# A change to a kernel

A Trainium2 kernel in raw Bass. Each change is traced through the code before it is run; then its result is given, and at the end why.

## The inputs

From the reference program:

~~~python
D_MODEL = 1024
BATCH = 1
SEQ = 256
DEPTH = 1
GRID_W = 64
CTX_LEN = 256
N_DA_HEADS = 4
DA_HEAD_DIM = 64
DA_V_DIM = 2 * DA_HEAD_DIM
QK_WIDTH = N_DA_HEADS * 2 * DA_HEAD_DIM
ATTN_WIDTH = N_DA_HEADS * DA_V_DIM
N_FOURIER_GROUPS = 4
FOURIER_GROUP_DIM = 128
FOURIER_WIDTH = N_FOURIER_GROUPS * FOURIER_GROUP_DIM
MIX_WIDTH = ATTN_WIDTH + FOURIER_WIDTH
IN_PROJ_WIDTH = 2 * QK_WIDTH + ATTN_WIDTH + FOURIER_WIDTH
ROPE_THETA = 10000.0
ROPE_AXIS_DIM = DA_HEAD_DIM // 2
Q_BLOCK = 128
N_GROUPS = 4
EXPERTS_PER_GROUP = 8
N_EXPERTS = N_GROUPS * EXPERTS_PER_GROUP
TOP_K = 2
D_EXPERT = 512
MOE_BLOCK = 128
N_MOD = 6
EPS = 1e-6
DEPTH_2 = 2
N_MIXERS = 4
D_FF = 2816
REL_BUCKETS = 32
REL_MAX_DIST = 2048
REL_HEADS = 8
A_HEADS = 8
A_HEAD_DIM = D_MODEL // A_HEADS
IDX_HEADS = 8
IDX_DIM = 64
TOPK_MAX = 256
A_SPLITS = (D_MODEL, 2 * D_MODEL, 3 * D_MODEL,
            3 * D_MODEL + IDX_HEADS * IDX_DIM,
            3 * D_MODEL + IDX_HEADS * IDX_DIM + IDX_DIM)
def setup_inputs(seed=0):
    out = dict(first_inputs(seed))
    for name, value in second_inputs(seed + 1).items():
        if name != "x":
            out[name + "_2"] = value
    return out
def setup_inputs(seed=0):
    import zlib
    import numpy as np
    out = dict(_drawn_inputs(seed))
    spreads = {}
    factors = {'g_mix_norm': 2.755,
     'lambda_q1': 3.524,
     'lambda_k1': 5.768,
     'g_subln': 3.322,
     'b_router_group': 5.204,
     'b_router_expert': 5.559,
     'b_b_in_2': 3.993,
     'b_ln_g_2': 3.439,
     'b_ln_b_2': 8.0,
     'g_ffn_norm': 3.057,
     'b_b_sp_2': 3.297}
    for name, (base, spread) in spreads.items():
        noise = np.random.default_rng([zlib.crc32(name.encode()), seed]).standard_normal(out[name].shape)
        drawn = base * np.exp(spread * noise) if base else spread * noise
        out[name] = __import__('jax').numpy.asarray(drawn.astype(out[name].dtype))
    for name, factor in factors.items():
        out[name] = (out[name] * factor).astype(out[name].dtype)
    return out
~~~

## The kernel

This version passes the check below. Parts that the changes do not touch are left out, as marked.

~~~python
import math
from contextlib import ExitStack
import numpy as np
import concourse.bass as bass
from concourse import mybir
ALU = mybir.AluOpType
ACT = mybir.ActivationFunctionType
F32 = mybir.dt.float32
F32R = mybir.dt.float32r
AX_X = mybir.AxisListType.X
P = 128
D = 1024
KT = D // P
T = 256
# ... lines 15 to 17 left out
UW = 256
# ... lines 19 to 21 left out
HEADS1, HD1 = 4, 64
NE, DE = 32, 512
SLOTS = 64
NP = NE // 2
EX_RING = 12
EX_UNIT = 2048
TAKES = SLOTS
FF = 2816
FFC = FF // UW
HEADS2 = 8
TOPK = 64
BH = 3072
BT = BH // P
BGROUPS = 8
LAMBDA_INIT = 0.8 - 0.6 * math.exp(-0.3 * 0)
FAR = -1.0e38
TAKEN = -3.0e38
ADA_GROUPS = 4
CONSTS = {}
_at = 0
# ... lines 42 to 48 stand in the diff
FIRST = CONSTS["ones"][1]
U_ADA1 = 0
U_IN = U_ADA1 + 8
U_ADA2 = U_IN + 8
U_OUT = U_ADA2 + 16
U_MOE = U_OUT + 4
U_F = [U_MOE]
U_A = U_F[0] + 3 * FFC
U_AOUT = U_A + 15
U_F.append(U_AOUT + 4)
U_F.append(U_F[1] + 3 * FFC)
U_B = U_F[2] + 3 * FFC
U_BOUT = U_B + 24
U_F.append(U_BOUT + 12)
C_F = [i * FFC for i in range(4)]
C_H = [0, FFC, 2 * FFC, 3 * FFC + 12]
C_HB = 3 * FFC
LOOP = 4
N_UNITS = U_F[3] + 3 * FFC
def gate_unit(u0, ch):
# ... lines 69 to 77 left out
def constants():
    c = np.zeros((P, NCONST), np.float64)
    def put(name, a):
        lo, _ = CONSTS[name]
        c[:a.shape[0], lo:lo + a.shape[1]] = a
    p = np.arange(P)
    put("ident", np.eye(P))
    put("ones", np.ones((P, P)))
    put("flip", np.eye(P)[::-1])
    rot = np.zeros((P, P))
# ... lines 88 to 92 left out
    put("rot", rot)
    tok = np.arange(T)
    inv = (np.float32(10000.0) ** (-np.arange(0, 32, 2, dtype=np.float32) / np.float32(32))).astype(np.float32)
    pos = np.stack([tok // 64, tok % 64]).astype(np.float32)
    ang = (pos[(p % 64) // 32] * inv[(p % 32) % 16][:, None]).astype(np.float32)
    put("cos", np.cos(ang.astype(np.float64)))
    put("sin", np.sin(ang.astype(np.float64)))
    n = np.outer(tok, tok) % T
    cn, sn = np.cos(2 * np.pi * n / T), np.sin(2 * np.pi * n / T)
    for t in range(TT):
        lo = CONSTS["dft_cos"][0] + t * T
        c[:, lo:lo + T] = cn[t * P:(t + 1) * P]
        lo = CONSTS["dft_sin"][0] + t * T
        c[:, lo:lo + T] = sn[t * P:(t + 1) * P]
    m = np.outer(p, p) % P
    put("dft_ccos", np.cos(2 * np.pi * m / P) / math.sqrt(T * P))
    put("dft_csin", -np.sin(2 * np.pi * m / P) / math.sqrt(T * P))
    for t in range(TT):
        lo = CONSTS["causal"][0] + t * T
        c[:, lo:lo + T] = np.where(tok[None, :] <= (t * P + p)[:, None], 0.0, FAR)
    dist = np.maximum(T - 1 - np.arange(512), 0)
    large = 16 + (np.log(np.maximum(dist, 1).astype(np.float32) / np.float32(16)) / np.float32(math.log(2048 / 16))
                  * np.float32(16)).astype(np.int32)
    bucket = np.where(dist < 16, dist, np.minimum(large, 31))
    put("buckets", (np.arange(32)[:, None] == bucket[None, :]).astype(np.float64))
    sel = np.zeros((P, 8))
    for g in range(ADA_GROUPS):
        sel[32 * g, 2 * g] = sel[32 * g + 1, 2 * g + 1] = 1.0
    put("sel", sel)
# ... lines 122 to 127 stand in the diff
          w_router_expert, b_router_expert, w_gate, w_up, w_down, g_final, norm_g_2, final_g_2,
          ffn_w_in_2, ffn_w_out_2, rel_table_2, a_w_in_2, a_w_out_2, b_w_in_2, b_b_in_2, b_ln_g_2,
          b_ln_b_2, b_w_sp_2, b_b_sp_2, b_w_out_2, consts, out):
    stack = ExitStack()
    with stack:
        def sb(name, shape, dt=F32):
            return stack.enter_context(nc.sbuf_tensor(name, shape, dt))
        def sem(name):
            return stack.enter_context(nc.semaphore(name))
        ring = sb("ring", [P, RING, KT * UW])
        xT = sb("xT", [P, KT, T])
        scr = sb("scr", [P, KT * T])
        hT = scr[:, :].rearrange("p (k t) -> p k t", k=KT)
        split_at = nc.sbuf_base
        w_hi, w_lo = sb("w_hi", [P, SPLIT, KT * UW], F32R), sb("w_lo", [P, SPLIT, KT * UW], F32R)
        h_at = nc.sbuf_base
        h_hi, h_lo = sb("h_hi", [P, KT, T], F32R), sb("h_lo", [P, KT, T], F32R)
        hid_at = nc.sbuf_base
        hid_hi, hid_lo = sb("hid_hi", [P, 2, 2, T], F32R), sb("hid_lo", [P, 2, 2, T], F32R)
        gated_at = nc.sbuf_base
        gated = sb("gated", [P, 6 * 512])
# ... lines 149 to 154 stand in the diff
        acc = stack.enter_context(nc.psum_tensor("acc", [P, KT, T], F32))
        wk = stack.enter_context(nc.psum_tensor("wk", [P, 4, 512], F32))
        accf = acc[:, :, :].rearrange("p k t -> p (k t)")
        def const(name):
            lo, hi = CONSTS[name]
            return con[:, lo:hi]
        sel = const("sel")
        ident, ones, rot, flip = const("ident"), const("ones"), const("rot"), const("flip")
        cosT, sinT = const("cos"), const("sin")
        dft_cos = const("dft_cos").rearrange("p (t n) -> p t n", t=TT)
        dft_sin = const("dft_sin").rearrange("p (t n) -> p t n", t=TT)
        dft_ccos, dft_csin = const("dft_ccos"), const("dft_csin")
        causal = const("causal").rearrange("p (t n) -> p t n", t=TT)
        buckets = const("buckets")
        groups = const("groups")
        before, slots = const("before"), const("slots")
        used = [0]
        def area(n, at=None):
            if at is None:
# ... lines 174 to 176 left out
            return arena[:, at:at + n]
# ... lines 178 to 211 left out
        std = sb("std", [P, T + TT])
# ... lines 213 to 230 left out
        sq_ready, ss_ready, std_ready = sem("sq_ready"), sem("ss_ready"), sem("std_ready")
# ... lines 232 to 241 left out
        sc_ps, max_ready, exp_ready, attn_ready = (sem("sc_ps"), sem("max_ready"), sem("exp_ready"),
                                                   sem("attn_ready"))
        at_ps, at_ready, pv_ps, pv_ready = sem("at_ps"), sem("at_ready"), sem("pv_ps"), sem("pv_ready")
        sub_sq, sub_ss, sub_std, sub_done = sem("sub_sq"), sem("sub_ss"), sem("sub_std"), sem("sub_done")
        resid_ready, bank_whole = sem("resid_ready"), sem("bank_whole")
        rt_ps, rt_sb, rt_max, rt_exp, rt_g = sem("rt_ps"), sem("rt_sb"), sem("rt_max"), sem("rt_exp"), sem("rt_g")
        gt_ps, gt_sb, gt_out, gates_in = sem("gt_ps"), sem("gt_sb"), sem("gt_out"), sem("gates_in")
        silu_ready, hidden_ready, tail_in = sem("silu_ready"), sem("hidden_ready"), sem("tail_in")
        h2_ps, h2_ready, rank_ps, rank_ready = sem("h2_ps"), sem("h2_ready"), sem("rank_ps"), sem("rank_ready")
        ex_in = [sem(f"ex_in{j}") for j in range(EX_RING)]
        ex_done, pick_ready = sem("ex_done"), sem("pick_ready")
        xg_ps, xg_ready = sem("xg_ps"), sem("xg_ready")
        ex_silu, ex_hidden, turned_ps, turned_ready = (sem("ex_silu"), sem("ex_hidden"), sem("turned_ps"),
                                                       sem("turned_ready"))
        y0_ps, y_ready = sem("y0_ps"), sem("y_ready")
        spread_ps, spread_ready, spread_done = sem("spread_ps"), sem("spread_ready"), sem("spread_done")
        fb_in, fb_up, fb_silu, fb_mul, fb_hidden, fb_down = (sem("fb_in"), sem("fb_up"), sem("fb_silu"),
                                                             sem("fb_mul"), sem("fb_hidden"), sem("fb_down"))
        bias_in = sem("bias_in")
        rel_used, mask_ready = sem("rel_used"), sem("mask_ready")
# ... lines 262 to 267 stand in the diff
        ln_mean, ln_var, ln_std, ln_ready = sem("ln_mean"), sem("ln_var"), sem("ln_std"), sem("ln_ready")
        first_closed = sem("first_closed")
        sp_ps, sp_done = sem("sp_ps"), sem("sp_done")
        fin_ps, fin_sb, out_done = sem("fin_ps"), sem("fin_sb"), sem("out_done")
        reldist_dram = nc.dram_tensor("reldist_dram", (HEADS2, 512), F32, kind="Internal").ap()
        gates_dram = nc.dram_tensor("gates_dram", (NE, T), F32, kind="Internal").ap()
        base1 = area(8192)
        x_rows, c_rows = base1[:, 0:2048], base1[:, 2048:4096]
        cT = base1[:, 4096:6144].rearrange("p (k t) -> p k t", k=KT)
        hcT = base1[:, 6144:8192].rearrange("p (k t) -> p k t", k=KT)
        x_rows = x_rows.rearrange("p (a d) -> p a d", a=TT)
        c_rows = c_rows.rearrange("p (a d) -> p a d", a=TT)
        prob = base1[:, 0:2048].rearrange("p (b m k) -> p b m k", b=2, m=2)
        attn = base1[:, 2048:3072].rearrange("p (b k) -> p b k", b=2)
        attnT = base1[:, 3072:5120].rearrange("p (b k t) -> p b k t", b=2, k=4)
        heads_o = base1[:, 5120:6144].rearrange("p (h t) -> p h t", h=4)
        dft_sb = base1[:, 6144:8192].rearrange("p (g a n) -> p g a n", g=4, a=2)
        mixT = area(2048).rearrange("p (k t) -> p k t", k=KT)
        raw = mixT
        qT = area(1024).rearrange("p (k t) -> p k t", k=4)
# ... lines 288 to 294 left out
        gates = arena[:, 0:NE * T].rearrange("p (e t) -> p e t", e=NE)
        lg = arena[:, 8192:8264].rearrange("p (t n) -> p t n", t=2)
        rt = arena[:, 8264:8264 + 512]
        gT = arena[:, 8800:9056]
        fb_w = arena[:, 11648:17792].rearrange("p (w n) -> p w n", w=3)
# ... lines 300 to 311 left out
        def ex_slot(j):
# ... lines 313 to 317 left out
            return arena[:, at:at + EX_UNIT]
# ... lines 319 to 324 left out
        flag = stack.enter_context(nc.sbuf_tensor("flag", [P, 1], mybir.dt.int32))
        used[0] = 0
        qA = area(2048).rearrange("p (k t) -> p k t", k=8)
        kA = area(2048).rearrange("p (k t) -> p k t", k=8)
        vA = area(2048).rearrange("p (k f) -> p k f", k=2)
        qiA = area(1024).rearrange("p (k t) -> p k t", k=4)
        kiA = area(256)
        wiA = area(16).rearrange("p (t h) -> p t h", t=2)
        bias = area(3072).rearrange("p (h j) -> p h j", h=8)
        score = area(512).rearrange("p (t k) -> p t k", t=2)
        amask = area(512).rearrange("p (t k) -> p t k", t=2)
        relb = area(1024).rearrange("p (b k) -> p b k", b=2)
        lgA = area(1024).rearrange("p (b t k) -> p b t k", b=2, t=2)
        prA = area(1024).rearrange("p (b t k) -> p b t k", b=2, t=2)
        ptA = area(1024).rearrange("p (b k t) -> p b k t", b=2, k=2)
        mixA = area(2048).rearrange("p (k t) -> p k t", k=8)
        top8 = area(16).rearrange("p (t k) -> p t k", t=2)
        stA = area(64)
        used[0] = 0
        uB = area(6144).rearrange("p (k t) -> p k t", k=BT)
        vB = area(6144).rearrange("p (t f) -> p t f", t=2)
        wspT = area(1024).rearrange("p (g t) -> p g t", g=8)
# ... lines 347 to 353 stand in the diff
        sil = gated[:, 0:1024].rearrange("p (b m t) -> p b m t", b=2, m=2)
        hid = gated[:, 1024:2048].rearrange("p (b m t) -> p b m t", b=2, m=2)
        spb = scr[:, 0:512].rearrange("p (j t k) -> p j t k", j=2, t=2)
        ropea = scr[:, 0:1024].rearrange("p (b k t) -> p b k t", b=2, k=2)
        ropeb = scr[:, 1024:2048].rearrange("p (b k t) -> p b k t", b=2, k=2)
        stdh, rstdh = gated[:, 0:1024], gated[:, 1024:2048]
        nmax, nbias, sums, rsum = (sm(16).rearrange("p (s m) -> p s m", m=2) for _ in range(4))
        reltab = sb("reltab", [32, HEADS2])
        reldist = gated[0:HEADS2, 0:512]
        rstd_ctx, std_ctx = gated[:, 1024:1024 + T], gated[:, 1280:1280 + T]
        mod_rows = gated[:, 2048:2560]
        rows2d = lambda v: v.rearrange("(r q) -> r q", q=P)
        ROWS = [(rows1[0:48, :], rows2d(b_ada[0])), (rows1[48:56, :], rows2d(g_mix_norm[0])),
                (rows1[56:64, :], rows2d(g_ffn_norm[0])), (rows1[64:72, :], rows2d(g_final)),
                (rows1[72:120, :], norm_g_2.rearrange("l n (r q) -> (l n r) q", q=P)),
                (rows1[120:128, :], rows2d(final_g_2)),
                (rows2[0:24, :], rows2d(b_b_in_2[0, 0:BH])), (rows2[24:48, :], rows2d(b_ln_g_2[0])),
                (rows2[48:72, :], rows2d(b_ln_b_2[0])), (rows2[72:73, :], g_subln),
                (rows3[0:1, :], lambda_q1), (rows3[1:2, :], lambda_q2),
# ... lines 373 to 382 left out
        ada_v = w_ada[0].rearrange("(k p) (b f) -> b k p f", p=P, f=KT * UW)
        in_v = w_in[0].rearrange("(k p) (u f) -> u p k f", p=P, f=UW)
        out_v = w_out[0].rearrange("(k p) (u f) -> u p k f", p=P, f=UW)
        gate_v = w_gate[0].rearrange("e (k p) (u f) -> u e p k f", p=P, f=UW)
        up_v = w_up[0].rearrange("e (k p) (u f) -> u e p k f", p=P, f=UW)
# ... lines 388 to 391 left out
        ffin_v = [ffn_w_in_2[i // 2, i % 2].rearrange("(k p) (u f) -> u p k f", p=P, f=UW) for i in range(4)]
        ffout_v = [ffn_w_out_2[i // 2, i % 2].rearrange("(u k p) f -> u p k f", p=P, k=2) for i in range(4)]
        aout_v = a_w_out_2[0].rearrange("(k p) (u f) -> u p k f", p=P, f=UW)
        ain_v = a_w_in_2[0].rearrange("(k p) f -> p k f", p=P)
        bin_v = b_w_in_2[0].rearrange("(k p) (u f) -> u p k f", p=P, f=UW)
        bout_v = b_w_out_2[0].rearrange("(u k p) f -> u p k f", p=P, k=2)
        A_UNITS = [3072, 3328, 3584] + [UW * u for u in range(12)]
        def slot_cols(u, w=UW):
# ... lines 400 to 402 left out
        fin = arena[:, 0:2048]
        sq2 = arena[:, 0:2048]
        std3, rstd3 = arena[:, 2048:2048 + T], arena[:, 2560:2560 + T]
        mix_hi = nc.alloc_sbuf_tensor_at("mix_hi", [P, KT, T], F32R, offset=gated_at)
        mix_lo = nc.alloc_sbuf_tensor_at("mix_lo", [P, KT, T], F32R, offset=hid_at)
        u_scaled_sb = nc.alloc_sbuf_tensor_at("u_scaled_sb", [P, 2, 2, T], F32, offset=hid_at)
        def halves(hi, v, w=UW, rows=False):
# ... lines 410 to 415 left out
        def split_high(v, i=None):
            if v >= split_of(N_UNITS):
                return
            u, n = unit_of(v), KT * (136 if v == TAIL else UW)
# ... lines 420 to 425 left out
            nc.scalar.activation(w_hi[:, v % SPLIT, 0:n], ring[:, u % RING, 0:n], ACT.Copy).then_inc(w_hi_ready, 1)
        def split_low(v, i=None, eng=nc.vector):
            if v >= split_of(N_UNITS):
                return
            u, n = unit_of(v), KT * (136 if v == TAIL else UW)
# ... lines 431 to 435 left out
        block = stack.enter_context(nc.Block())
# ... lines 437 to 447 left out
        def _(sp):
# ... lines 449 to 528 left out
            for a, lo in enumerate(A_UNITS):
# ... lines 530 to 535 left out
                else:
                    fetch(u, slot_cols(u), ain_v[:, :, lo:lo + UW])
# ... lines 538 to 554 left out
        def _(pe):
# ... lines 556 to 592 left out
            def first_rows3(dst, v, fresh):
                wh, wl = halves(w_hi, v), halves(w_lo, v)
                for t in range(TT):
                    r = slice(t * P, (t + 1) * P)
                    for k in range(KT):
                        if t == 0:
                            pe.wait_ge(h_hi_ready, fresh + k + 1)
                        mm(dst[:, t * UW:(t + 1) * UW], h_hi[:, k, r], wh[:, k, :], start=t == 0 and k == 0, stop=False,
                           skip_group_check=True)
                        mm(dst[:, t * UW:(t + 1) * UW], h_hi[:, k, r], wl[:, k, :], start=False, stop=False,
                           skip_group_check=True)
                for t in range(TT):
                    r = slice(t * P, (t + 1) * P)
                    for k in range(KT):
                        if t == 0:
                            pe.wait_ge(h_lo_ready, fresh + k + 1)
                        last = mm(dst[:, t * UW:(t + 1) * UW], h_lo[:, k, r], wh[:, k, :], start=False, stop=False,
                                  skip_group_check=True)
                return last
            def project_rows3(dst, v, close_row=None, closes=True):
                wh, wl = halves(w_hi, v), halves(w_lo, v)
                for t in range(TT):
                    r = slice(t * P, (t + 1) * P)
                    for k in range(KT):
                        last = triple(dst[:, t * UW:(t + 1) * UW], (h_hi[:, k, r], h_lo[:, k, r]),
# ... lines 618 to 627 left out
            def project_rows(dst, w, src):
                for t in range(TT):
                    for k in range(KT):
                        last = mm(dst[:, t * UW:(t + 1) * UW], src[:, k, t * P:(t + 1) * P], w[:, k, :],
# ... lines 632 to 699 left out
            pe.wait_ge(std_ready, 1)
# ... lines 701 to 730 left out
            for r in range(4):
                pe.wait_ge(grp_out, r + 1)
                if r == 0:
                    pe.wait_ge(std_ready, 2)
# ... lines 735 to 845 left out
            mm(wk[:, 3, 0:NE], before, chosen[0], start=True, stop=True)
            mm(wk[:, 3, NE:2 * NE], ones, chosen[0], start=True, stop=False)
            mm(wk[:, 3, NE:2 * NE], before, chosen[1], start=False, stop=True)
# ... lines 849 to 873 left out
            def expert_pair(p, i):
# ... lines 875 to 881 left out
                for s in range(4):
                    both_in(s)
                    for q in range(4):
                        k = 4 * (s % 2) + q
                        for j in range(2):
                            own = slice(j * SLOTS, (j + 1) * SLOTS)
# ... lines 888 to 900 left out
                for s in range(2):
                    both_in(4 + s)
                    for half in range(2):
                        for f in range(2):
                            for j in range(2):
                                own = slice(j * SLOTS, (j + 1) * SLOTS)
# ... lines 907 to 954 left out
            def swiglu(u0, c0, ch0, n, j_norm, before_last=None):
                fresh = KT * (j_norm + 1)
                def gate_up(u, ch, i):
                    for j in range(2):
# ... lines 959 to 964 left out
                        elif ch == 1 and i is None:
                            pe.wait_ge(std_ready, j_norm + 4)
# ... lines 967 to 1019 left out
            pe.wait_ge(std_ready, 5)
# ... lines 1021 to 1063 left out
                    last = mm(o, vA[:, k, h * P:(h + 1) * P], ptA[:, h % 2, k, :], start=(k == 0), stop=(k == 1))
                last.then_inc(apv_ps, 1)
            a_scores(0)
            a_scores(1)
            for h in range(HEADS2):
                if h + 2 < HEADS2:
                    a_scores(h + 2)
                a_turn(h)
                if h >= 1:
                    a_values(h - 1)
            a_values(HEADS2 - 1)
            pe.wait_ge(mix_lo_ready, 2 + HEADS2)
            for a in range(4):
                last = project3(accf[:, a * 512:(a + 1) * 512], split(U_AOUT + a), src=(mix_hi, mix_lo))
                last.then_inc(unit_done, 1)
            feed(1, 2)
            def turn_wsp():
                pe.wait_ge(wsp_masked, 1)
                for gr in range(BGROUPS):
                    last = nc.tensor.transpose(wkf[:, 4 + gr // 2, (gr % 2) * P:(gr % 2 + 1) * P], wsp[:, gr, :], ident)
# ... lines 1084 to 1090 stand in the diff
                v = split(U_B + a)
                if a == 0:
                    pe.wait_ge(wsp_ready, 1)
                first_banks.append(b)
                if a == 0:
                    return first_rows3(b, v, 5 * KT)
                return project_rows3(b, v, closes=False)
            for a in range(3):
                n = g[0]
                pe.wait_ge(grp_out, n - 3)
                open_rows(wk[:, n % 4, :], a).then_inc(unit_done, 1)
# ... lines 1102 to 1109 stand in the diff
                last.then_inc(first_closed, 1)
            for j in range(2):
                last = mm(accf[:, j * 512:(j + 1) * 512], ones,
                          wspT[:, 4 * j:4 * j + 4, :].rearrange("p g t -> p (g t)"), start=True, stop=True)
            last.then_inc(w1_ps, 1)
            for a in range(3, 12):
                v = split(U_B + a)
                group(lambda b: project_rows3(b, v, lambda b, t: close_row(b, t, a)), ends_unit=True)
            for a in range(12, 24):
                v = split(U_B + a)
                group(lambda b: project3(b, v), ends_unit=True)
            pe.wait_ge(ln_ready, 2)
            pe.wait_ge(grp_out, g[0])
            def spatial(q):
                if q >= 4:
                    pe.wait_ge(sp_done, q - 3)
                for j in range(2):
                    f = 2 * q + j
                    for t in range(TT):
                        last = mm(wk[:, q % 4, j * T + t * P:j * T + (t + 1) * P], vB[:, t, f * P:(f + 1) * P],
# ... lines 1130 to 1149 left out
        def _(act):
            chain = [0]
            def link(ins):
                chain[0] += 1
                ins.then_inc(act_step, 1)
                act.wait_ge(act_step, chain[0])
# ... lines 1156 to 1165 left out
            A(cols[:, 0:P], accf[:, 16:16 + P], ACT.Copy).then_inc(cols_ready, 1)
            A(cols[:, P + 16:P + NR2], accf[:, 16 + P:NR2 + P], ACT.Copy).then_inc(cols_ready, 1)
            A(lam_cols[0:64, :], accf[0:64, 256:260], ACT.Copy).then_inc(cols_ready, 1)
            def mod_row(b, done, bank):
# ... lines 1170 to 1172 left out
                A(mod_rows, accf[:, bank * 512:(bank + 1) * 512], ACT.Copy).then_inc(modrow_ready, 1)
# ... lines 1174 to 1178 left out
            def root(n, ps, dst=std):
                act.wait_ge(ss_ready, n + 1)
                A(dst[:, 0:T], ps, ACT.Sqrt, bias=eps_col, scale=1.0 / D).then_inc(std_ready, 1)
# ... lines 1182 to 1192 left out
            def fold(j, gcol, before=lambda c: None):
                for c in range(4):
                    before(c)
                    act.wait_ge(resid_ready, 4 * (j + 1) + c + 1)
                    for k in (2 * c, 2 * c + 1):
                        A(h_hi[:, k, :], xT[:, k, :], ACT.Copy, scale=gcol[:, k:k + 1]).then_inc(h_hi_ready, 1)
# ... lines 1199 to 1203 left out
            def fold_root(j, bank):
# ... lines 1205 to 1208 left out
                A(std[:, 0:n], wk[:, bank, 0:n], ACT.Sqrt, bias=eps_col if j else eps2_col, scale=1.0 / D).then_inc(std_ready, 1)
# ... lines 1210 to 1215 left out
            A(w_hi[:, 0, 0:KT * UW // 2], ring[:, U_IN % RING, 0:KT * UW // 2], ACT.Copy).then_inc(first_hi, 1)
# ... lines 1217 to 1223 left out
            A(w_hi[:, 0, KT * UW // 2:], ring[:, U_IN % RING, KT * UW // 2:], ACT.Copy).then_inc(w_hi_ready, 1)
# ... lines 1225 to 1237 left out
            def take(dst, unit=None, two=False, scale=1.0):
                b = bank(unit)
                A(dst, b.rearrange("p (k t) -> p k t", k=2) if two else b, ACT.Copy, scale=scale).then_inc(grp_out, 1)
# ... lines 1241 to 1244 left out
            for c in range(4):
                last = A(cT[:, 2 * c:2 * c + 2, :].rearrange("p k t -> p (k t)"), accf[:, c * 512:(c + 1) * 512], ACT.Copy)
# ... lines 1247 to 1259 left out
            A(reldist[:, :], accf[0:HEADS2, 512:1024], ACT.Copy).then_inc(reldist_sb, 1)
# ... lines 1261 to 1265 left out
            for j in range(2):
                take(vv[:, 2:4, j * UW:(j + 1) * UW], two=True)
                take(vv[:, 0:2, j * UW:(j + 1) * UW], U_IN + 4 + j, two=True)
                if j == 0:
                    split_high(7)
            for j in range(2):
                take(ff[:, :, j * UW:(j + 1) * UW], U_IN + 6 + j, two=True)
# ... lines 1273 to 1277 left out
            for pair in range(2):
                b = bank()
                A(half(mixT[:, 4 + 2 * pair:6 + 2 * pair, :]), b, ACT.Copy)
                A(half(h_hi[:, 4 + 2 * pair:6 + 2 * pair, :]), b, ACT.Copy).then_inc(grp_out, 1)
# ... lines 1282 to 1289 left out
            def turned(s):
# ... lines 1291 to 1294 left out
                A(attnT[:, h % 2, :, t * P:(t + 1) * P],
                  accf[:, 0:512].rearrange("p (k t) -> p k t", k=4),
                  ACT.Copy).then_inc(at_ready, 1)
            def head_out(h):
                act.wait_ge(pv_ps, h + 1)
                A(heads_o[:, h, :], accf[:, 1536 + (h % 2) * T:1536 + (h % 2 + 1) * T], ACT.Copy).then_inc(pv_ready, 1)
# ... lines 1301 to 1330 left out
            A(h_hi[:, 0:4, :], mixT[:, 0:4, :], ACT.Copy).then_inc(mix_hi_ready, 1)
# ... lines 1332 to 1336 left out
            A(lg, wk[:, 1, 0:128].rearrange("p (t n) -> p t n", t=2)[:, :, 0:36], ACT.Copy).then_inc(rt_sb, 1)
            act.wait_ge(h2_ps, 1)
            A(h2[:, 0, :, :], accf[:, 0:D].rearrange("p (q k) -> p k q", k=KT), ACT.Copy).then_inc(h2_ready, 1)
# ... lines 1340 to 1346 left out
            def gathered(p, i, half):
                n = 2 * p + half + 1
                act.wait_ge(xg_ps, n if i is None else i * 4 + n)
                A(xg[:, p % 2, 4 * half:4 * half + 4, :].rearrange("p k s -> p (k s)"), wk[:, 1, :],
                  ACT.Copy).then_inc(xg_ready, 1)
            def expert_pair(p, i):
# ... lines 1353 to 1360 left out
                A(y_rows[:, 0:512], wk[:, 2, :], ACT.Copy).then_inc(y_ready, 1)
# ... lines 1362 to 1368 left out
            with act.If(act.value_load(flag[0:1, 0:1], min_val=0, max_val=1)):
                act.wait_ge(gt_ps, 1)
                A(gT[0:NE, :], wk[0:NE, 2, 0:T], ACT.Copy).then_inc(gt_sb, 1)
# ... lines 1372 to 1374 left out
                for q in range(4):
                    act.dma_start(gates[:, 8 * q:8 * q + 8, :],
                                  gates_dram[8 * q:8 * q + 8, :].rearrange("(o e) t -> o e t", o=1)
                                  .to_broadcast([P, 8, T])).then_inc(gates_in, 16)
# ... lines 1379 to 1382 left out
            def swiglu(u0, c0, n, j_norm):
# ... lines 1384 to 1391 left out
                def high(ch, i):
                    act.wait_ge(hidden_ready, c0 + ch + 1 if i is None else i * LOOP + (c0 + ch + 1))
                    A(hid_hi[:, ch % 2, :, :], hid[:, ch % 2, :, :], ACT.Copy).then_inc(hid_hi_ready, 1)
# ... lines 1395 to 1435 left out
            for a in range(4):
                b = bank(U_A + 11 + a)
                for t in range(TT):
                    last = A(vA[:, t, a * UW:(a + 1) * UW], b[:, t * UW:(t + 1) * UW], ACT.Copy,
# ... lines 1440 to 1450 left out
            def a_turned(h):
# ... lines 1452 to 1454 left out
                A(ptA[:, h % 2, :, :].rearrange("p k t -> p (k t)"), wk[:, 2 + h % 2, :], ACT.Copy).then_inc(apt_ready, 1)
            def a_out(h):
                act.wait_ge(apv_ps, h + 1)
                o = accf[:, (h % 2) * 512:(h % 2) * 512 + T]
                A(mixA[:, h, :], o, ACT.Copy)
                A(mix_hi[:, h, :], o, ACT.Copy).then_inc(apv_ready, 1)
            a_exps(0)
            for h in range(HEADS2):
                if h + 1 < HEADS2:
                    a_exps(h + 1)
                a_turned(h)
                if h >= 1:
                    a_out(h - 1)
            a_out(HEADS2 - 1)
            fold(2, norm2[:, 16:24], lambda c: c < 3 and split_high(VA + 15 + c))
            split_high(VA + 18)
            swiglu(U_F[1], C_F[1], FFC, 2)
            act.wait_ge(resid_ready, 16)
            act.dma_start(wsp, b_w_sp_2[0].rearrange("g t s -> t g s")).then_inc(wsp_in, 16)
            act.dma_start(bspb, b_b_sp_2[0].rearrange("(o g) t -> o g t", o=1).to_broadcast([P, BGROUPS, P])).then_inc(wsp_in, 16)
            fold(3, norm2[:, 24:32])
            split_high(after_feed(1))
# ... lines 1477 to 1488 stand in the diff
                if a < 3:
                    act.wait_ge(first_closed, a + 1)
                for t in range(TT):
                    last = A(vB[:, t, a * UW:(a + 1) * UW], b[:, t * UW:(t + 1) * UW], ACT.Gelu_apprx_tanh,
                             scale=rstd[:, T + t:T + t + 1], accum_out=stB[:, 12 * t + a:12 * t + a + 1])
                last.then_inc(grp_out, 1)
                if a == 1:
                    act.wait_ge(w1_ps, 1)
                    A(wsum.rearrange("p g t -> p (g t)"), accf[:, 0:1024], ACT.Copy).then_inc(w1_ready, 1)
                if a < 11:
                    split_high(VB + a + 1)
            for a in range(12):
                act.wait_ge(grp_out, 43 + 12 + a + 1)
                for m in range(2):
                    last = A(uB[:, 2 * a + m, :], u_scaled_sb[:, a % 2, m, :], ACT.Gelu_apprx_tanh,
                             bias=bu_cols[:, 2 * a + m:2 * a + m + 1])
                last.then_inc(u_ready, 1)
                split_high(VB + 12 + a)
                if a == 0:
                    act.wait_ge(ln_mean, 1)
                if a in (0, 2, 4, 6):
# ... lines 1510 to 1513 left out
                    A(sqB[:, 0:BH // 2], vB[:, t, hf * (BH // 2):(hf + 1) * (BH // 2)], ACT.Square,
                      bias=stB[:, 26 + t:27 + t], accum_out=stB[:, 28 + q:29 + q]).then_inc(ln_var, 1)
                if a == 8:
                    act.wait_ge(ln_mean, 2)
                    A(stB[:, 34:36], stB[:, 32:34], ACT.Sqrt, bias=eps_col, scale=1.0 / BH).then_inc(ln_std, 1)
            def pair_high(q):
# ... lines 1520 to 1522 left out
                A(hid_hi[:, q % 2, :, :], uB[:, 2 * q:2 * q + 2, :], ACT.Copy).then_inc(hid_hi_ready, 1)
# ... lines 1524 to 1535 left out
            A(fin[:, 0:D], accf[:, 0:D], ACT.Copy).then_inc(fin_sb, 1)
            act.wait_ge(fin_ps, 2)
            A(fin[:, D:2 * D], accf[:, D:2 * D], ACT.Copy).then_inc(fin_sb, 1)
        @block.gpsimd
        def _(pool):
            def low(dst, src, hi, ready):
                nc.gpsimd.tensor_tensor(dst, src, hi.bitcast(F32), ALU.subtract).then_inc(ready, 1)
            def hidden(ch0, n):
                def one(ch, i):
                    pool.wait_ge(hid_hi_ready, ch0 + ch + 1 if i is None else i * LOOP + (ch0 + ch + 1))
                    low(hid_lo[:, ch % 2, :, :], hid[:, ch % 2, :, :], hid_hi[:, ch % 2, :, :], hid_lo_ready)
# ... lines 1547 to 1558 left out
            for r in range(4):
# ... lines 1560 to 1565 left out
                nc.gpsimd.tensor_tensor(ropeb[:, r % 2, :, :], raw[:, 2 * r:2 * r + 2, :],
                                        cosT.rearrange("p (o t) -> p o t", o=1).to_broadcast([P, 2, T]),
                                        ALU.mult).then_inc(rope_cos, 1)
            pool.wait_ge(grp_out, 20)
            low(h_lo[:, 4:8, :], mixT[:, 4:8, :], h_hi[:, 4:8, :], mix_lo_ready)
# ... lines 1571 to 1573 left out
            for h in range(HEADS2):
                pool.wait_ge(apv_ready, h + 1)
                low(mix_lo[:, h, :], mixA[:, h, :], mix_hi[:, h, :], mix_lo_ready)
# ... lines 1577 to 1581 left out
            for q in range(BT // 2):
                pool.wait_ge(hid_hi_ready, C_HB + q + 1)
                low(hid_lo[:, q % 2, :, :], uB[:, 2 * q:2 * q + 2, :], hid_hi[:, q % 2, :, :], hid_lo_ready)
            hidden(C_H[3], FFC)
        @block.vector
        def _(dve):
            chain = [0]
            def link(ins):
                chain[0] += 1
                ins.then_inc(dve_step, 1)
                dve.wait_ge(dve_step, chain[0])
# ... lines 1593 to 1602 left out
            dve.wait_ge(std_ready, 1)
            link(V.reciprocal(rstd[:, 0:T], std[:, 0:T]))
            V.tensor_tensor(hT, xT[:, :, :], rstd[:, 0:T].rearrange("p (o t) -> p o t", o=1).to_broadcast([P, KT, T]),
                            ALU.mult).then_inc(x_scaled, 1)
            def modulation(lo, hi):
                for j in range(2):
                    for b in range(lo // 16, hi // 16):
                        at = 1024 + 32 * b
                        last = V.tensor_tensor(
                            mod[:, 16 * b:16 * b + 16, j].rearrange("p (g c) -> p c g", g=4),
                            accf[:, at:at + 32].rearrange("p (c g j) -> p c g j", c=4, g=4)[:, :, :, j],
                            ada_b[:, 16 * b:16 * b + 16].rearrange("p (g c) -> p c g", g=4), ALU.add)
# ... lines 1615 to 1617 left out
            for j in range(2):
                last = V.scalar_tensor_tensor(a_mix[:, j, :], mod[:, 8:16, j], 1.0, g_mix, ALU.add, ALU.mult)
            last.then_inc(mod_ready, 1)
            dve.wait_ge(mod_ready, 1)
            def norm(n, src, dst, gcol):
                dve.wait_ge(std_ready, n + 1)
                link(V.reciprocal(rstd[:, 0:T], std[:, 0:T]))
# ... lines 1625 to 1627 left out
            half = KT * UW // 2
            def shifted(k):
                return V.tensor_scalar(hcT[:, k, :], hT[:, k, :], a_mix[:, 0, k:k + 1], mod[:, k, 0:1], ALU.mult, ALU.add)
# ... lines 1631 to 1651 left out
            dve.wait_ge(std_ready, 2)
# ... lines 1653 to 1659 left out
            link(V.tensor_scalar(neg_lam, neg_lam, -LAMBDA_INIT, None, ALU.add))
            for v in range(SPLIT + 1, 8):
                split_low(v)
            for r in range(4):
# ... lines 1664 to 1666 left out
                link(V.tensor_tensor(tmp, accf[:, r * 512:(r + 1) * 512].rearrange("p (k t) -> p k t", k=2),
                                     sinT.rearrange("p (o t) -> p o t", o=1).to_broadcast([P, 2, T]), ALU.mult))
                dst = qT[:, 2 * r:2 * r + 2, :] if r < 2 else kT[:, 2 * r - 4:2 * r - 2, CTX:CTX + T]
                V.tensor_tensor(dst, tmp, ropeb[:, r % 2, :, :], ALU.add).then_inc(rope_done, 1)
            def maxima(s):
                dve.wait_ge(sc_ps, s + 1)
                link(V.tensor_reduce(out=nmax[:, s, :], in_=wk[:, 2 * (s % 2):2 * (s % 2) + 2, :], op=ALU.max, axis=AX_X))
                V.tensor_scalar(nbias[:, s, :], nmax[:, s, :], -(HD1 ** -0.5), None, ALU.mult).then_inc(max_ready, 1)
            def combine(s):
# ... lines 1676 to 1681 left out
                V.scalar_tensor_tensor(attn[:, s % 2, :], prob[:, s % 2, 0, :], rsum[:, s, 0:1], prob[:, s % 2, 1, :],
                                       ALU.mult, ALU.add).then_inc(attn_ready, 1)
# ... lines 1684 to 1691 left out
            V.scalar_tensor_tensor(a_ffn, mod[:, 32:40, 0], 1.0, g_ffn, ALU.add, ALU.mult).then_inc(mod_ready, 1)
# ... lines 1693 to 1705 left out
            for a in range(4):
                dve.wait_ge(unit_done, U_OUT + a + 1)
                for m in (2 * a, 2 * a + 1):
                    last = V.scalar_tensor_tensor(xT[:, m, :], acc[:, m, :], mod[:, 16 + m, 0:1], xT[:, m, :],
                                                  ALU.mult, ALU.add)
# ... lines 1711 to 1716 left out
            for t in range(TT):
# ... lines 1718 to 1724 left out
                link(V.tensor_reduce(out=gmax, in_=lg[:, t, 0:4], op=ALU.max, axis=AX_X))
                V.tensor_scalar(gneg, gmax, -1.0, None, ALU.mult)
                link(V.scalar_tensor_tensor(pick, lg[:, t, 0:4], gmax, groups[:, 0:4], ALU.is_equal, ALU.mult))
                link(V.tensor_reduce(out=first, in_=pick, op=ALU.min, axis=AX_X))
                link(V.tensor_scalar(pick, groups[:, 0:4], first, None, ALU.is_equal))
                link(V.tensor_scalar(off, pick, 1.0e30, -1.0e30, ALU.mult, ALU.add))
                V.memset(rt[:, e0 + 32:e0 + 40], -2.0e30)
                for gr in range(4):
                    last = V.tensor_scalar(rt[:, e0 + 8 * gr:e0 + 8 * gr + 8], lg[:, t, 4 + 8 * gr:12 + 8 * gr],
                                           pick[:, gr:gr + 1], off[:, gr:gr + 1], ALU.mult, ALU.add)
# ... lines 1735 to 1742 left out
            for t in range(TT):
# ... lines 1744 to 1749 left out
                link(V.scalar_tensor_tensor(e2, e2, 1.0, gsum, ALU.add, ALU.mult))
# ... lines 1751 to 1756 left out
            for t in range(TT):
                last = V.scalar_tensor_tensor(rank[:, t, :], wk[:, 3, NE * t:NE * (t + 1)], 1.0, rt[:, 80 * t:80 * t + NE],
                                              ALU.add, ALU.mult)
            link(last)
            link(V.tensor_scalar(rank, rank, -1.0, None, ALU.add))
            V.scalar_tensor_tensor(over, rank, float(TAKES), rt[:, 256:320].rearrange("p (t e) -> p t e", t=TT),
                                   ALU.is_ge, ALU.mult)
            link(V.tensor_reduce(out=most, in_=wk[:, 3, 64:64 + NE], op=ALU.max, axis=AX_X))
            V.tensor_scalar(flag[:, :], most, float(TAKES), None, ALU.is_gt).then_inc(rank_ready, 1)
            def choose(p, i):
                for j in range(2):
                    e = 2 * p + j if i is None else i * 4 + (2 * p + j)
                    for t in range(TT):
                        V.tensor_scalar(pick_at[:, t, j * SLOTS:(j + 1) * SLOTS], slots, r_rank[:, e, t:t + 1], None,
# ... lines 1771 to 1773 left out
            def turned_pick(p, i):
                dve.wait_ge(spread_ps, p + 1 if i is None else i * 2 + (p + 1))
                V.tensor_copy(spread[:, p % 2, :], wk[:, 0, 0:T])
                for j in range(2):
                    own = slice(j * SLOTS, (j + 1) * SLOTS)
# ... lines 1779 to 1822 left out
            def added(dst, sq):
                link(V.tensor_tensor(sq[:, 0:4 * T], sq[:, 0:4 * T], sq[:, 4 * T:8 * T], ALU.add))
                link(V.tensor_tensor(sq[:, 0:2 * T], sq[:, 0:2 * T], sq[:, 2 * T:4 * T], ALU.add))
                return V.tensor_tensor(dst, sq[:, 0:T], sq[:, T:2 * T], ALU.add)
            def fold(j, gcol, resid, next_split=None):
# ... lines 1828 to 1839 left out
                if j == 0:
                    dve.wait_ge(y_done, 4)
                    link(added(sq_sum[:, 0:T], sq2))
                    last = V.scalar_tensor_tensor(sq_sum[:, 0:T], sq_sum[:, T:2 * T], EPS, sq_sum[:, 0:T], ALU.mult,
                                                  ALU.add)
                last.then_inc(sum_ready, 1)
            def fold_root(j):
                dve.wait_ge(std_ready, j + 4)
                n = T + TT if j in (1, 4) else T
                V.reciprocal(rstd[:, 0:n], std[:, 0:n]).then_inc(rstd_ready, 1)
                dve.wait_ge(rstd_ready, j + 1)
            def by_rstd():
                return rstd[:, 0:T].rearrange("p (o t) -> p o t", o=1).to_broadcast([P, 2, T])
# ... lines 1853 to 1895 left out
            def moe_resid(c):
                for m in (2 * c, 2 * c + 1):
                    last = V.scalar_tensor_tensor(xT[:, m, :], acc[:, m, :], mod[:, 40 + m, 0:1], xT[:, m, :],
                                                  ALU.mult, ALU.add)
# ... lines 1900 to 1912 left out
            def ffn_resid(n, c):
                m = slice(2 * c, 2 * c + 2)
                whole(n if n < 3 else 4, c, U_F[n] + 3 * FFC)
                V.scalar_tensor_tensor(xT[:, m, :], acc[:, m, :], 0.5, xT[:, m, :], ALU.mult, ALU.add).then_inc(resid_ready, 1)
# ... lines 1917 to 1946 left out
            for t in range(TT):
                for pair in range(2):
                    for odd in range(2):
                        dve.wait_ge(grp_out, g0 + 5 + r)
                        for j in range(2):
                            h = 4 * pair + 2 * j + odd
                            ins = V.scalar_tensor_tensor(score[:, t, :], relb[:, r % 2, j * T:(j + 1) * T],
                                                         wiA[:, t, h:h + 1], score[:, t, :], ALU.mult, ALU.add)
# ... lines 1955 to 1959 left out
            link(V.tensor_tensor(score, score, causal, ALU.add))
# ... lines 1961 to 1978 left out
            def a_maxima(h):
# ... lines 1980 to 1982 left out
                link(V.tensor_tensor(lgA[:, h % 2, :, :], wk[:, h % 2, :].rearrange("p (t k) -> p t k", t=2), amask,
                                     ALU.add))
                link(V.tensor_reduce(out=stA[:, 32 + 2 * h:34 + 2 * h], in_=lgA[:, h % 2, :, :], op=ALU.max, axis=AX_X))
# ... lines 1986 to 1995 left out
            for h in range(HEADS2):
                if h + 1 < HEADS2:
                    a_maxima(h + 1)
                a_normal(h)
            def a_resid(a):
                dve.wait_ge(unit_done, U_AOUT + a + 1)
                V.tensor_tensor(xT[:, 2 * a:2 * a + 2, :], acc[:, 2 * a:2 * a + 2, :],
                                xT[:, 2 * a:2 * a + 2, :], ALU.add).then_inc(resid_ready, 1)
                if a < 2:
                    split_low(VA + 15 + a)
            fold(2, norm2[:, 16:24], a_resid, VA + 17)
            split_low(VA + 18)
            swiglu(U_F[1], C_F[1], C_H[1], FFC, 2)
            fold(3, norm2[:, 24:32], lambda c: ffn_resid(1, c), after_feed(1) - 1)
            split_low(after_feed(1))
            swiglu(U_F[2], C_F[2], C_H[2], FFC, 3)
            fold(4, norm2[:, 32:40], lambda c: ffn_resid(2, c), after_feed(2) - 1)
            split_low(after_feed(2))
            fold_root(4)
# ... lines 2015 to 2020 stand in the diff
                    if 2 + f * 10 // BT != a:
                        continue
                    V.scalar_tensor_tensor(affB[:, f, :], wsum[:, f // 3, :], lnb_cols[:, f:f + 1], bspb[:, f // 3, :],
                                           ALU.mult, ALU.add)
            dve.wait_ge(grp_out, 43 + 12)
            link(V.tensor_reduce(out=stB[:, 24:26], in_=stB[:, 0:24].rearrange("p (t a) -> p t a", t=2),
                                 op=ALU.add, axis=AX_X))
            V.tensor_scalar(stB[:, 26:28], stB[:, 24:26], -1.0 / BH, None, ALU.mult).then_inc(ln_mean, 1)
            def scaled_u(a):
                dve.wait_ge(unit_done, U_B + 12 + a + 1)
                if a >= 2:
                    dve.wait_ge(u_ready, a - 1)
                V.tensor_tensor(u_scaled_sb[:, a % 2, :, :], wk[:, (43 + 12 + a) % 4, :].rearrange("p (m t) -> p m t", m=2),
                                by_rstd(), ALU.mult).then_inc(grp_out, 1)
            for a in range(12, 19):
                scaled_u(a - 12)
                split_low(VB + a)
            dve.wait_ge(ln_var, 4)
            V.tensor_reduce(out=stB[:, 32:34], in_=stB[:, 28:32].rearrange("p (t a) -> p t a", t=2),
                            op=ALU.add, axis=AX_X).then_inc(ln_mean, 1)
# ... lines 2041 to 2045 left out
            for t in range(TT):
                V.tensor_scalar(vB[:, t, :], vB[:, t, :], stB[:, 26 + t:27 + t], stB[:, 36 + t:37 + t],
                                ALU.add, ALU.mult).then_inc(ln_ready, 1)
# ... lines 2049 to 2053 left out
            def spatial(q):
                dve.wait_ge(sp_ps, q + 1)
                for j in range(2):
                    f = 2 * q + j
                    y = spb[:, j, :, :]
                    last = V.scalar_tensor_tensor(
                        y, wk[:, q % 4, j * T:(j + 1) * T].rearrange("p (t k) -> p t k", t=2), lng_cols[:, f:f + 1],
                        affB[:, f, :].rearrange("p (o t) -> p o t", o=1).to_broadcast([P, 2, P]), ALU.mult, ALU.add)
# ... lines 2062 to 2072 left out
            def b_resid(c):
                m = slice(2 * c, 2 * c + 2)
                whole(3, c, U_BOUT + 12)
                V.tensor_tensor(xT[:, m, :], acc[:, m, :], xT[:, m, :], ALU.add).then_inc(resid_ready, 1)
# ... lines 2077 to 2083 left out
_INS = ["x", "c", "ctx", "c_ctx", "w_ada", "b_ada", "g_mix_norm", "g_ffn_norm", "w_in", "lambda_q1", "lambda_k1",
        "lambda_q2", "lambda_k2", "g_subln", "w_fourier", "w_out", "w_router_group", "b_router_group",
        "w_router_expert", "b_router_expert", "w_gate", "w_up", "w_down", "g_final", "norm_g_2", "final_g_2",
        "ffn_w_in_2", "ffn_w_out_2", "rel_table_2", "a_w_in_2", "a_w_out_2", "b_w_in_2", "b_b_in_2", "b_ln_g_2",
# ... lines 2088 to 2107 left out
~~~

## The check

Each version is built for the chip and then run in the instruction-level simulator with its race detector on. The run must end, and the outputs must be finite and agree with the reference within bounds. A version can fail by a data race, a semaphore race, a deadlock, NaN or inf, wrong values, a read of memory that it has not written, or a refusal by the build. The simulator fills memory that was never written with NaN and refuses most reads of bytes that still belong to an earlier tile. The race detector takes semaphore waits and drains, with what follows from them, as order. Queue order serves between TensorE's matmuls and transposes, except in the row-tile case below; on another engine it does not order a compute instruction's write after an earlier compute instruction's read, whatever the distance. It also counts as data races, when nothing orders them, two engines on one PSUM bank and 32-partition quadrant, reads included; two matmuls from different row tiles of one tiling mode into one bank and quadrant; and two Pool instructions in which different Q7 cores both read or both write the same 16 partitions, the cores being counted from each operand's start partition. A wait on an engine's compute instruction covers its earlier compute instructions. Most reads of SBUF or PSUM bytes last written under another tensor's name are refused, padding included.

## Change 1, to the kernel above

~~~diff
--- before.py
+++ after.py
@@ -42,7 +42,7 @@
 for _name, _w in (("ident", P), ("sel", 8), ("ones", P), ("buckets", 512), ("rot", P), ("flip", P), ("cos", T), ("sin", T),
                   ("dft_cos", TT * T), ("dft_sin", TT * T), ("dft_ccos", P), ("dft_csin", P),
                   ("causal", TT * T), ("groups", 8),
-                  ("before", P), ("slots", SLOTS)):
+                  ("before", P), ("slots", SLOTS), ("parts", 4)):
     CONSTS[_name] = (_at, _at + _w)
     _at += _w
 NCONST = _at
@@ -122,6 +122,8 @@
     put("groups", np.tile(np.arange(8)[None, :] - 99.0, (P, 1)))
     put("before", np.triu(np.ones((P, P)), 1))
     put("slots", np.tile(np.where(np.arange(SLOTS) < TAKES, np.arange(SLOTS), -7)[None, :], (P, 1)))
+    low = np.array([[0, 1, 0, 1], [0, 0, 1, 1]]).T
+    put("parts", np.stack([low[:, 0], 1 - 2 * low[:, 0], low[:, 1], 1 - 2 * low[:, 1]], axis=1))
     return c.astype(np.float32)
 def build(nc, x, c, ctx, c_ctx, w_ada, b_ada, g_mix_norm, g_ffn_norm, w_in, lambda_q1, lambda_k1,
           lambda_q2, lambda_k2, g_subln, w_fourier, w_out, w_router_group, b_router_group,
@@ -149,6 +151,7 @@
         con = sb("con", [P, NCONST])
         cols = sb("cols", [P, 2 * P])
         small = sb("small", [P, 352])
+        arena_at = nc.sbuf_base
         arena = sb("arena", [P, 18432])
         ex_ring = nc.alloc_sbuf_tensor_at("ex_ring", [P, 2 * SPLIT, EX_UNIT], F32, offset=split_at)
         h2 = nc.alloc_sbuf_tensor_at("h2", [P, TT, KT, P], F32, offset=h_at)
@@ -262,6 +265,7 @@
         a_ps, a_max, a_exp, a_norm = sem("a_ps"), sem("a_max"), sem("a_exp"), sem("a_norm")
         apt_ps, apt_ready, apv_ps, apv_ready = (sem("apt_ps"), sem("apt_ready"), sem("apv_ps"),
                                                 sem("apv_ready"))
+        std_high, bin_high, bin_ready = sem("std_high"), sem("bin_high"), sem("bin_ready")
         wsp_in, wsp_masked, wsp_ps, wsp_ready = (sem("wsp_in"), sem("wsp_masked"), sem("wsp_ps"),
                                                  sem("wsp_ready"))
         w1_ps, w1_ready, binrow_in = sem("w1_ps"), sem("w1_ready"), sem("binrow_in")
@@ -347,7 +351,14 @@
         bspb = area(1024).rearrange("p (g t) -> p g t", g=8)
         wsum = area(1024).rearrange("p (g t) -> p g t", g=8)
         wsp = area(1024).rearrange("p (g t) -> p g t", g=8)
-        binrow = arena[0:1, 15360:15360 + BH]
+        binrow = arena[0:4, 15360:15360 + BH]
+        spb4 = arena[0:4, 6144:6144 + BH]
+        stdt4 = arena[0:4, 5120:5120 + T]
+        bin4 = nc.alloc_sbuf_tensor_at("bin4", [4, BH], F32R, offset=arena_at)[:, :]
+        binh = nc.alloc_sbuf_tensor_at("binh", [4, BH], F32R, offset=arena_at + 4 * 9216)[:, :]
+        std4 = nc.alloc_sbuf_tensor_at("std4", [4, T], F32R, offset=arena_at + 4 * BH)[:, :]
+        stdh4 = nc.alloc_sbuf_tensor_at("stdh4", [4, T], F32R, offset=arena_at + 4 * (BH + T))[:, :]
+        parts = const("parts")[0:4, :]
         stB = sm(64)
         affB = gated[:, 0:BT * P].rearrange("p (k t) -> p k t", k=BT)
         sqB = scr
@@ -1084,7 +1095,7 @@
                 last.then_inc(wsp_ps, 1)
             feed(2, 3, turn_wsp)
             def close_row(b, t, a):
-                return mm(b[:, t * UW:(t + 1) * UW], std[0:1, t * P:(t + 1) * P], binrow[0:1, a * UW:(a + 1) * UW],
+                return mm(b[:, t * UW:(t + 1) * UW], std4[:, t * P:(t + 1) * P], bin4[:, a * UW:(a + 1) * UW],
                           start=False, stop=True, skip_group_check=True)
             first_banks = []
             def open_rows(b, a):
@@ -1102,8 +1113,7 @@
                 if a == 1:
                     totals(4, (n + 2) % 4)
                 g[0] += 1
-            pe.wait_ge(std_ready, 8)
-            pe.wait_ge(binrow_in, 16)
+            pe.wait_ge(bin_ready, 1)
             for a in range(3):
                 for t in range(TT):
                     last = close_row(first_banks[a], t, a)
@@ -1477,12 +1487,16 @@
             swiglu(U_F[2], C_F[2], FFC, 3)
             act.wait_ge(wsp_ps, 1)
             A(wspT.rearrange("p g t -> p (g t)"), wk[:, 2:4, :].rearrange("p b n -> p (b n)"), ACT.Copy).then_inc(wsp_ready, 1)
-            act.dma_start(binrow, b_b_in_2[:, BH:2 * BH]).then_inc(binrow_in, 16)
+            act.dma_start(binrow, b_b_in_2[:, BH:2 * BH].to_broadcast([4, BH])).then_inc(binrow_in, 16)
             fold(4, norm2[:, 32:40])
             split_high(after_feed(2))
             VB = split_of(U_B) + SPLIT
             fold_root(4, 2)
             split_high(VB)
+            act.wait_ge(std_ready, 8)
+            A(stdh4, std[0:4, 0:T], ACT.Copy).then_inc(std_high, 1)
+            act.wait_ge(binrow_in, 16)
+            A(binh, binrow, ACT.Copy).then_inc(bin_high, 1)
             act.wait_ge(rstd_ready, 5)
             for a in range(12):
                 b = bank(U_B + a)
@@ -2015,6 +2029,13 @@
             VB = split_of(U_B) + SPLIT
             for a in range(12):
                 split_low(VB + a)
+                if a == 0:
+                    dve.wait_ge(std_high, 1)
+                    link(V.tensor_scalar(stdt4, stdh4.bitcast(F32), parts[:, 1:2], None, ALU.mult))
+                    V.scalar_tensor_tensor(std4, std[0:4, 0:T], parts[:, 0:1], stdt4, ALU.mult, ALU.add)
+                    dve.wait_ge(bin_high, 1)
+                    link(V.tensor_scalar(spb4, binh.bitcast(F32), parts[:, 3:4], None, ALU.mult))
+                    V.scalar_tensor_tensor(bin4, binrow, parts[:, 2:3], spb4, ALU.mult, ALU.add).then_inc(bin_ready, 1)
                 if a == 2:
                     dve.wait_ge(w1_ready, 1)
                 for f in range(BT):
~~~

### Trace

1. Hunks in order.
 - `CONSTS` gains `("parts", 4)`, and `con` grows by 16 bytes per partition.
 - `constants()` fills a 4x4 `parts` block.
 - `arena_at = nc.sbuf_base` is recorded just before `arena`.
 - Semaphores `std_high`, `bin_high` and `bin_ready` are added.
 - `binrow` goes from 1 to 4 partitions. `spb4` and `stdt4` are arena slices. `bin4`, `binh`, `std4` and `stdh4` are F32R tensors laid over the arena.
 - `close_row` contracts 4 rows in F32R instead of 1 row in fp32.
 - PE swaps `std_ready >= 8` and `binrow_in >= 16` for `bin_ready >= 1`.
 - ACT broadcasts the bias DMA to 4 rows and writes `stdh4` and `binh`.
 - DVE writes `stdt4`, `std4`, `spb4` and `bin4` after `split_low(VB)`.

2. Constants. `low` is [[0,0],[1,0],[0,1],[1,1]]. The four columns of `parts` are low0, 1-2·low0, low1, 1-2·low1, so shape (4,4) fits `lo:lo+4`. `parts[:, 0:1]` and the rest are [4,1] F32 pointers starting at partition 0. DVE has already used later columns of `con`, such as `groups` and `slots`. The load of `con` is in left-out lines, but `NCONST` is computed after the new entry.

3. Is `arena_at` the true start of `arena`? `con` was 3536 columns = 14144 bytes, a multiple of 32. It is now 3540 columns = 14160 bytes, which is not. `cols` (1024 bytes) and `small` (1408 bytes) lie between, and both are multiples of 128. If starts are rounded, `cols` absorbs the rounding and the base after `small` is aligned. If they are not rounded, the base is exact. Either way the offset equals the arena's start. No slip arises.

4. Footprints, in arena elements.
 - `bin4`: 0..3072.
 - `std4`: 3072..3328.
 - `stdh4`: offset 4*(3072+256), so 3328..3584.
 - `stdt4`: 5120..5376.
 - `spb4`: 6144..9216.
 - `binh`: 9216..12288.
 - `binrow`: 15360..18432.

 `uB` is 0..6144, `vB` 6144..12288 and `wspT` starts at 12288, so no two new regions meet and `wspT` is untouched. `binrow` ends exactly at the arena's width.

5. Arithmetic. `stdt4 = stdh4*(1-2·low0)` and `std4 = std*low0 + stdt4`. Rows 0 and 2 give the high part, and rows 1 and 3 give std - high. `bin4` gives high on rows 0 and 1, low on rows 2 and 3. The sum over four rows is hh + lh + hl + ll = (h+l)(h+l), the product wanted. `std` must hold the same value in rows 0..3. It comes from a sum broadcast over partitions, since `rstd[:, 0:T]` is applied to every partition of `xT` as a per-token factor. So rows 0:4 agree.

6. Operand legality. `close_row` has lhsT `std4[:, t*P:(t+1)*P]` = [4,128] and rhs `bin4[:, a*UW:...]` = [4,256], both F32R, both at partition 0. The output is 256 fp32 in one bank. Writers are ACT Copy and DVE with an F32R output, so the bytes are rounded at the write, as for `w_hi`. `bitcast(F32)` is taken on APs. The two SBUF inputs of each `scalar_tensor_tensor` start at partition 0, so the VectorE different-quadrant hang in the Trainium skill ("VectorE: DVE Perf Modes") cannot arise. Could four contraction rows pick another row tile than one row did? Both begin at partition 0 and fit in 32 rows, so the row tile is 0 in both.

7. `binrow` DMA. `wsp` occupies 15360..16384 and PE transposes from it. ACT has `act.wait_ge(wsp_ps, 1)` before the DMA, which covers rows 1..3 as well as row 0. Columns 16384.. held `mixA` until 17680 and `stA` until 17760. Those were read before `U_AOUT` finished or by DVE in the A phase, and the chain through `resid_ready` and two swiglus orders them. The source [1,3072] broadcast to [4,3072] repeats only the source, which the DMA page permits.

8. ACT additions. `act.wait_ge(std_ready, 8)` follows `fold_root(4, 2)`, which increments it itself; DVE's `fold_root` waits `j + 4` = 8 for the same value. `stdh4` then reads complete `std`. `binrow_in >= 16` precedes the read of `binrow`. No wait here needs a later ACT instruction.

9. DVE additions. `std[0:4]` is safe after `fold_root(4)` waited 8. `stdh4` is covered by `std_high >= 1`, and `stdt4` by `link`. `binh` and, through ACT's wait, the DMA's `binrow` are covered by `bin_high >= 1`; `spb4` again by `link`. `bin_ready` sits on the last instruction and covers the earlier `std4` write.

10. Does `bin4` overwrite `sq2` (arena 0..2048) while it is still in use? If fold 4 squares there, the squares feed `sum_ready`, then PE `totals(4, ...)`, then ACT's Sqrt, then `std_high`. DVE's write comes after that wait, so this closes by semaphore rather than by queue order.

11. Deadlock. PE opens n = 43, 44, 45 in banks 3, 0, 1, and `totals` goes to bank 2 at n = 44. It then waits `bin_ready`. That needs DVE past `split_low(VB)`, whose `w_hi`/`w_lo` slot was last used by unit a = 0, already finished by `open_rows(...).then_inc(unit_done, 1)`. It also needs ACT past `split_high(VB)`, which has the same need. The value of `SPLIT` is left out. With 2 or more, opening a = 2 needs at most split `VB`, which both engines issue before the new waits. ACT's `rstd_ready >= 5` is given by DVE before its loop. No cycle appears.

12. What did the removed waits protect? PE reuses bank 2 at n = 46, after ACT's Sqrt read it. `std_ready >= 8` ordered that. Now the order runs Sqrt, ACT's `std_ready` wait, `std_high`, DVE, `bin_ready`, PE. Both `std` and `binrow` data reach PE only through `std4` and `bin4`, so neither wait is missed.

13. Overwrite by `vB`. At a = 0 ACT writes `vB[:, 0, 0:256]` (6144..) and `vB[:, 1, 0:256]` (9216..), over `spb4` and `binh`. It first waits `first_closed >= 1`, which PE gives after `bin_ready`, so DVE's reads are over. At a = 6 and a = 11 the same order holds. Every byte of `vB` is rewritten under the arena's name before DVE, PE or the Square pass reads it.

14. Overwrite by `uB`. `bin4` and `std4` are read by PE until the row group a = 11. ACT's first `uB` write waits `grp_out >= 56`, which needs DVE's `scaled_u(0)`, which waits `unit_done >= U_B + 13`, later than every `close_row`. k = 12 and 13 (over `std4` and `stdh4`) come at a = 6, and k = 20 (over `stdt4`) at a = 10. Later reads of `uB` see bytes written under the arena's name.

15. Weighing. Three more semaphores cannot be totalled from the printed lines. The riskiest access is the F32R scratch placed over `vB` and `uB`. It is closed by `pe.wait_ge(bin_ready, 1)` ahead of `first_closed`, and by the `unit_done` wait in `scaled_u`. The second risk, bank 2, is closed by the `std_high` chain. Nothing found fails, so the forecast is a pass, with some doubt over left-out lines.

Verdict before the run: it passes the check (chance of passing: 86 in 100).

### Result

The version passed the check. It also gave the right result on a Trainium2 chip.

## Why change 1 passed

A near version failed with a data race:

~~~text
RaceCondition: Single-core race (core 0)
READ(std) without proper synchronization with prior op WRITE(std) which is Activation instruction #533, but this READ is only synchronized with Activation instructions through #531.
Prior Instruction I-11664 : ACT Activation wait:S[ss_ready]>=8 out=[dt.float32@std_set:[[258, 128], [1, 258]]] in=[dt.float32@wk_set+1024:[[2048, 128], [1, 258]], dt.float32@small_set+120:[[352, 128], [1, 1]], 0.0009765625, 0] func=ActivationFunctionType.Sqrt  update:S[std_ready]++1
[cut]
~~~

From that version to this one:

~~~diff
--- before.py
+++ after.py
@@ -354,4 +354,5 @@
         binrow = arena[0:4, 15360:15360 + BH]
         spb4 = arena[0:4, 6144:6144 + BH]
+        stdt4 = arena[0:4, 5120:5120 + T]
         bin4 = nc.alloc_sbuf_tensor_at("bin4", [4, BH], F32R, offset=arena_at)[:, :]
         binh = nc.alloc_sbuf_tensor_at("binh", [4, BH], F32R, offset=arena_at + 4 * 9216)[:, :]
@@ -1493,4 +1494,5 @@
             fold_root(4, 2)
             split_high(VB)
+            act.wait_ge(std_ready, 8)
             A(stdh4, std[0:4, 0:T], ACT.Copy).then_inc(std_high, 1)
             act.wait_ge(binrow_in, 16)
@@ -2030,6 +2032,6 @@
                 if a == 0:
                     dve.wait_ge(std_high, 1)
-                    link(V.tensor_scalar(spb4[:, 0:T], stdh4.bitcast(F32), parts[:, 1:2], None, ALU.mult))
-                    V.scalar_tensor_tensor(std4, std[0:4, 0:T], parts[:, 0:1], spb4[:, 0:T], ALU.mult, ALU.add)
+                    link(V.tensor_scalar(stdt4, stdh4.bitcast(F32), parts[:, 1:2], None, ALU.mult))
+                    V.scalar_tensor_tensor(std4, std[0:4, 0:T], parts[:, 0:1], stdt4, ALU.mult, ALU.add)
                     dve.wait_ge(bin_high, 1)
                     link(V.tensor_scalar(spb4, binh.bitcast(F32), parts[:, 3:4], None, ALU.mult))
~~~

The easiest break is inside ACT. `fold_root(4, 2)` writes `std` with a Sqrt, and a few lines later `A(stdh4, std[0:4, 0:T], ACT.Copy)` reads it on the same engine. By the check's rule only waits, drains and what follows from them order this pair. `act.wait_ge(std_ready, 8)` supplies that wait, since the Sqrt raises `std_ready` to 8.

The near version lacks that line. Its message names the earlier party: Activation instruction #533, the Sqrt with `update:S[std_ready]++1`, while the read is synchronized with Activation only through #531. The reader's own line is cut. It is likely the `stdh4` copy, because DVE's reads of `std` follow its wait for `std_ready` at `j + 4` = 8.

The same diff separates a second pair. Before, `std4` was made by reading `spb4[:, 0:T]`, and the next DVE write was `spb4` itself, with only ACT's `bin_high` awaited between. By the check's rule queue order does not cover that write after a read. `stdt4`, at columns 5120 to 5376, is disjoint from `spb4` at 6144 to 9216. The message does not mention this pair; alone it is not run. What the near version would do on a chip is also not run.

The trace in hindsight. The forecast was right. Step 8 decided it: it names `act.wait_ge(std_ready, 8)` after the Sqrt that increments the same semaphore, and the near run shows that removing it races. Recounted: `con` grows from 3536 to 3540 columns, banks are 3, 0, 1 for 43 to 45, and `uB` first waits for 56.

Step 9 checks that `stdt4` is written before its read but never asks about `spb4` being rewritten after one; only the disjoint footprints of step 4 cover that. Steps 7, 10 and 11 leaned on left-out lines (the A-phase chain, where fold 4 squares, the value of `SPLIT`), and step 3 on how starts are rounded. The pass settles those doubts for the simulator, as well as the semaphore total.

To carry over. When a new instruction reads a buffer that an earlier instruction of the same ACT or DVE queue wrote, or rewrites scratch that one has just read, find the semaphore wait or an explicit drain between the two or show that the bytes are disjoint.
